# A change to a kernel

A Trainium2 kernel in raw Bass. Each change is traced through the code before it is run; then its result is given, and at the end why.

## The inputs

From the reference program:

~~~python
D_MODEL = 1024
BATCH = 1
SEQ = 512
DEPTH = 2
D_MIX = D_MODEL
A_WIDTH = D_MIX // 2
B_WIDTH = D_MIX - A_WIDTH
A_HEADS = 4
A_HEAD_DIM = A_WIDTH // A_HEADS
CHUNK = 128
B_HEADS = 4
B_VAL_DIM = B_WIDTH // B_HEADS
B_KEY_DIM = B_VAL_DIM // 2
QK_WIDTH = B_HEADS * B_KEY_DIM
GATE_RANK = 16
GATE_NORMALIZER = 16.0
N_IN = 2 * A_WIDTH + 2 * QK_WIDTH + 2 * B_WIDTH + 2 * GATE_RANK
D_FF = 2816
CONV_WIDTH = 3
EPS = 1e-6
kernel_name = "hybrid_gmlp_gla_convffn_encoder"
_drawn_inputs = setup_inputs
def setup_inputs(seed: int = 0) -> dict:
    key = jax.random.key(seed)
    ks = jax.random.split(key, 20)
    f32 = jnp.float32
    nrm = lambda k, shape, scale: jax.random.normal(k, shape, f32) * scale
    return {
        "x": nrm(ks[0], (BATCH, SEQ, D_MODEL), 1.0),
        "g_mix": 1.0 + nrm(ks[1], (DEPTH, D_MODEL), 0.02),
        "w_in": nrm(ks[2], (DEPTH, D_MODEL, N_IN), D_MODEL ** -0.5),
        "w_s": nrm(ks[3], (DEPTH, A_HEADS, CHUNK, CHUNK), CHUNK ** -0.5),
        "b_s": 1.0 + nrm(ks[4], (DEPTH, A_HEADS, CHUNK), 0.1),
        "ln_g": 1.0 + nrm(ks[5], (DEPTH, A_HEADS, A_HEAD_DIM), 0.02),
        "ln_b": nrm(ks[6], (DEPTH, A_HEADS, A_HEAD_DIM), 0.02),
        "w_gate_f": nrm(ks[7], (DEPTH, GATE_RANK, QK_WIDTH), GATE_RANK ** -0.5),
        "b_gate_f": nrm(ks[8], (DEPTH, QK_WIDTH), 0.1),
        "w_gate_b": nrm(ks[9], (DEPTH, GATE_RANK, QK_WIDTH), GATE_RANK ** -0.5),
        "b_gate_b": nrm(ks[10], (DEPTH, QK_WIDTH), 0.1),
        "g_gla": 1.0 + nrm(ks[11], (DEPTH, B_HEADS, B_VAL_DIM), 0.02),
        "w_out": nrm(ks[12], (DEPTH, D_MIX, D_MODEL), D_MIX ** -0.5),
        "g_ffn": 1.0 + nrm(ks[13], (DEPTH, D_MODEL), 0.02),
        "w_up": nrm(ks[14], (DEPTH, D_MODEL, 2 * D_FF), D_MODEL ** -0.5),
        "conv_w": nrm(ks[15], (DEPTH, CONV_WIDTH, 2 * D_FF), CONV_WIDTH ** -0.5),
        "conv_b": nrm(ks[16], (DEPTH, 2 * D_FF), 0.02),
        "w_down": nrm(ks[17], (DEPTH, D_FF, D_MODEL), D_FF ** -0.5),
        "g_final": 1.0 + nrm(ks[18], (D_MODEL,), 0.02),
    }
def setup_inputs(seed=0):
    import zlib
    import numpy as np
    out = dict(_drawn_inputs(seed))
    spreads = {}
    factors = {'ln_g': 4.7,
     'ln_b': 4.745,
     'b_gate_f': 3.6,
     'b_gate_b': 3.343,
     'g_gla': 5.315,
     'g_ffn': 2.988,
     'conv_b': 3.093,
     'g_final': 2.906}
    for name, (base, spread) in spreads.items():
        noise = np.random.default_rng([zlib.crc32(name.encode()), seed]).standard_normal(out[name].shape)
        drawn = base * np.exp(spread * noise) if base else spread * noise
        out[name] = __import__('jax').numpy.asarray(drawn.astype(out[name].dtype))
    for name, factor in factors.items():
        out[name] = (out[name] * factor).astype(out[name].dtype)
    return out
~~~

## The kernel

This version passes the check below. Parts that the changes do not touch are left out, as marked.

~~~python
from contextlib import ExitStack
import concourse.bass as bass
from concourse import mybir
F32 = mybir.dt.float32
F32R = mybir.dt.float32r
U32 = mybir.dt.uint32
ALU = mybir.AluOpType
AXIS = mybir.AxisListType
ACT = mybir.ActivationFunctionType
P = 128
D, S, DEPTH = 1024, 512, 2
KT = D // P
CH = S // P
HEADS, DK = 4, 64
# ... lines 15 to 17 left out
H = S // 2
# ... lines 19 to 39 left out
PART_QUADS = (range(0, FIRST_QUADS), range(FIRST_QUADS, FIRST_QUADS + KP), range(FIRST_QUADS + KP, QUADS))
# ... lines 41 to 58 left out
def unit_of(q, i):
    return QUAD_UNIT[q] + (FIRST_ORDER.index(i) if q == 0 else i)
# ... lines 61 to 76 left out
def wide(i, half):
    return N_WIDE + 2 * WIDE_ORDER.index(i) + half
SECOND = RING - 1
MIXER_LOADS = 5
LOADS = [MIXER_LOADS + 2 + FULL_PARTS * (2 if j == RING - 1 else 1) for j in range(RING)]
# ... lines 82 to 87 stand in the diff
        + ["ffn_spread"])
NSIDE = len(SIDE)
PAIRED = {f"score_{d}{h}": (2 * h + "fb".index(d) + 2) % RING for h in range(4) for d in "fb"}
PAIRED |= {f"z{t}": (t + 3) % RING for t in range(4)}
# ... lines 92 to 94 left out
X_GROUPS = ((0,), (1,), (2,), (3,), (4, 5), (6, 7))
W_PARTS = (slice(0, 2 * P), slice(2 * P, 4 * P), slice(4 * P, SLAB))
def encoder(nc, xT, slabs, rank_w, gate_w, gate_b, spatial_w, spatial_b, ln_gb, gains, gla_gain, conv, consts, outT):
    with ExitStack() as ctx:
        def sb(name, shape, dt=F32):
            return ctx.enter_context(nc.sbuf_tensor(name, shape, dt))
        def sem(name):
            return ctx.enter_context(nc.semaphore(name))
# ... lines 103 to 105 left out
        with (nc.sbuf_tensor("m_hi", [P, KP * 3 * H], F32R) as m_hi,
              nc.sbuf_tensor("m_lo", [P, KP * 3 * H], F32R) as m_lo):
# ... lines 108 to 132 left out
        rstdT = sb("rstdT", [P, S])
        ssq = sb("ssq", [P, S])
# ... lines 135 to 142 left out
        gains_sb = sb("gains_sb", [P, (2 * DEPTH + 1) * KT])
# ... lines 144 to 147 left out
        ones = ones_r[:, :].bitcast(F32)
        eps = sb("eps", [P, 1])
        std = sb("std", [P, CH])
        rstd = sb("rstd", [P, CH])
# ... lines 152 to 160 left out
        ident, after = (consts_sb[:, i * P:(i + 1) * P] for i in range(2))
        def slot(i, n=1):
            return arena[:, i * S:(i + n) * S]
        kT, qT = [slot(0), slot(1)], [slot(2), slot(3)]
        A = [slot(h) for h in range(4)]
        keT = [slot(4 + t) for t in range(4)]
        kend = [slot(c) for c in range(4)]
# ... lines 168 to 174 stand in the diff
        vb = [slot(16 + t) for t in range(4)]
        mt = vb
        state = arena[:, 20 * S:23 * S].rearrange("p (s d r e) -> p s d r e", s=3, d=2, r=2)
        z = [slot(i) for i in range(4)]
        t_raw, pair_raw = slot(2, 2)[:, 0:3 * H], slot(20, 2)
        t1_raw = mixer_sb[:, SLAB:2 * SLAB]
        m_pair_raw = [slot(16, 2), slot(18, 2), slot(20, 2), slot(16, 2)]
        m_raw, m1_raw = va[:, 0:3 * H], va[:, 2 * S:4 * S]
# ... lines 183 to 186 left out
        p5_copy, p1_copy, u2_copy = slot(20), slot(21), slot(22)
# ... lines 188 to 194 left out
        raw0, raw1, raw2 = [raw(0), slot(4, 2)], [raw(1), slot(6, 2)], [raw(2), mixer_sb[:, 0:SLAB]]
# ... lines 196 to 198 left out
        ffn_sq = [slot(0), slot(1)]
        acc = [ctx.enter_context(nc.psum_tensor(f"acc{i}", [P, S], F32)) for i in range(RING)]
# ... lines 201 to 206 left out
        ssq_part = side_banks[2][:, :]
        side_at = {name: i for i, name in enumerate(SIDE)}
        def side(name):
            return side_banks[PAIRED[name] if name in PAIRED else side_at[name] % RING]
# ... lines 211 to 216 stand in the diff
                return (feat_hi if hi else feat_lo)[:, k * S:(k + 1) * S]
            return (feat2_hi if hi else feat2_lo)[:, (k - 4) * S:(k - 3) * S]
        def rank_part(lo):
            return rank_split[:, :].rearrange("p (k copy two r) -> p k copy two r", k=KT, copy=2, two=2)[:, :, :, lo, :]
        def rank_of(L):
            raw = rank_raw[:, bass.ds(L * RW, RW)].rearrange("p (k r) -> p k r", k=KT)
            return raw.unsqueeze(2).broadcast_to([P, KT, 2, 2 * RANK])
        def xg_out(m):
            return slot(12 + m)
# ... lines 226 to 235 left out
        side_ready = sem("side_ready")
        scored = [sem("scored_even"), sem("scored_odd")]
        o_summed = sem("o_summed")
        ones_set = sem("ones_set")
        rank_hi_done, rank_lo_done = sem("rank_hi_done"), sem("rank_lo_done")
        xg_hi_done, xg_ready = sem("xg_hi_done"), sem("xg_ready")
# ... lines 242 to 248 stand in the diff
        softplus_done, negative_done, cum_done = sem("softplus_done"), sem("negative_done"), sem("cum_done")
        total_done = sem("total_done")
        cum_exp_done = sem("cum_exp_done")
        end_exp_done = sem("end_exp_done")
# ... lines 253 to 269 left out
        final_done, out_stored = sem("final_done"), sem("out_stored")
        half_ready, x_half_done = sem("half_ready"), sem("x_half_done")
        sq_half_done, ssq_half_done = sem("sq_half_done"), sem("ssq_half_done")
# ... lines 273 to 278 left out
        s3_added = [sem(f"s3_added{i}") for i in range(2)]
        s4_added = [sem(f"s4_added{i}") for i in range(2)]
        s2_loaded = [sem(f"s2_loaded{i}") for i in range(2)]
        s2_added = [sem(f"s2_added{i}") for i in range(2)]
# ... lines 283 to 288 stand in the diff
                                                      sem("t_raw_done"))
        t_hi_done, t_ready = sem("t_hi_done"), sem("t_ready")
        t1_hi_done, t1_ready = sem("t1_hi_done"), sem("t1_ready")
        copied = sem("copied")
# ... lines 293 to 311 left out
        def load_x(eng, g):
            first, n = X_GROUPS[g][0], len(X_GROUPS[g])
# ... lines 314 to 318 left out
        def _(sp):
            def low_of(L, unit):
                sp.wait_ge(lo_done, L * NU + (unit + 1 + RING))
            def load_slab(L, n, j):
                sp.dma_start(raw(j), block_of(L * NS + n)).then_inc(raw_loaded[j], 16)
            def load_first(L, j):
                sp.wait_ge(lo_done, L * NU + (j + 1))
                load_slab(L, j, j)
            def load_wide(L):
                for t in range(2):
                    sp.wait_ge(z_ready[t], L * 2 + 2)
                sp.dma_start(two(wide_raw[2]), wide_block(L, 0)).then_inc(third_loaded, 16)
                low_of(L, N_VB + 1)
                sp.dma_start(two(wide_raw[0]), wide_block(L, 0)).then_inc(first_loaded, 16)
                low_of(L, N_VB + 3)
                sp.dma_start(two(wide_raw[1]), wide_block(L, 1)).then_inc(wide_loaded, 16)
                low_of(L, wide(S2_, 1))
                sp.wait_ge(s4_made, 16 * L + 16)
                sp.dma_start(two(wide_raw[2]), wide_block(L, 2)).then_inc(third_loaded, 16)
                low_of(L, wide(S4_, 1))
                sp.wait_ge(third_added, 48 * L + 48)
                sp.dma_start(two(wide_raw[1]), wide_block(L, 3)).then_inc(wide_loaded, 16)
# ... lines 341 to 348 left out
            def load_a21(L, q):
                sp.dma_start(raw1[PARITY[q]], block(L, q, 1)).then_inc(a21_loaded[PARITY[q]], 16)
            def load_a11(L, q):
                sp.dma_start(raw0[PARITY[q]], block(L, q, 0)).then_inc(a11_loaded[PARITY[q]], 16)
            def load_a12(L, q):
                sp.dma_start(raw2[PARITY[q]], block(L, q, 2)).then_inc(a12_loaded[PARITY[q]], 16)
            def load_a22(L, q):
                sp.dma_start(raw(3), block(L, q, 3)).then_inc(a22_loaded, 16)
            def load_s2(L, q):
                sp.dma_start(s2_raw[PARITY[q]], block(L, q, 0)).then_inc(s2_loaded[PARITY[q]], 16)
            def load_down(L, d, m):
                source = block_of(L * NS + (DOWN_SLAB[d] + m))
                if d and m < SECOND:
                    sp.dma_start(second[m], source).then_inc(second_loaded[m], 16)
                else:
                    sp.dma_start(raw(m % RING), source).then_inc(raw_loaded[m % RING], 16)
            def load_first_part(L):
# ... lines 366 to 373 left out
                sp.dma_start(raw(2), block(L, 0, 2)).then_inc(a12_again, 16)
# ... lines 375 to 378 left out
                sp.wait_ge(t1_ready, (L * 2 + 2) * KP)
                sp.wait_ge(t_raw_done, (L * 2 + 2) * KP)
# ... lines 381 to 409 left out
            def load_next_first(L, d):
                first = PART_QUADS[d][-1] + 1
# ... lines 412 to 416 left out
            def load_quads(L, d):
                first, last = PART_QUADS[d][0], PART_QUADS[d][-1]
# ... lines 419 to 470 left out
            sp.dma_start(rank_raw[:, 0:DEPTH * RW], rank_w).then_inc(rank_loaded, 16)
            load_first(0, 2)
            load_first(0, 3)
            with sp.Fori(0, DEPTH) as L:
                with sp.If(L > 0):
                    for j in range(RING):
                        load_first(L, j)
                with sp.If(L < 1):
                    sp.dma_start(consts_sb[:, :], consts).then_inc(vec_loaded, 16)
                    sp.dma_start(gla_sb[:, :], gla_gain).then_inc(vec_loaded, 16)
                    sp.dma_start(conv_sb[:, :], conv).then_inc(vec_loaded, 16)
                    sp.dma_start(gate_b_sb[:, :], gate_b).then_inc(vec_loaded, 16)
                for dst, src in (
                        (gate_sb[:, :], gate_w[bass.ds(L, 1), :, :].rearrange("o p n -> (o p) n")),
                        (spatial_sb[:, :], spatial_w[bass.ds(L, 1), :, :].rearrange("o p n -> (o p) n")),
                        (spatial_b_sb[:, :], spatial_b[bass.ds(L, 1), :].broadcast_to([P, HEADS * P])),
                        (ln_sb[:, :], ln_gb[bass.ds(L, 1), :].broadcast_to([P, 2 * HEADS * P]))):
                    sp.dma_start(dst, src).then_inc(par_loaded, 16)
# ... lines 489 to 492 left out
                load_first_part(L)
                for d in range(1, LAST + 1):
                    load_quads(L, d)
# ... lines 496 to 506 stand in the diff
        @block.gpsimd
        def _(pool):
            pool.memset(ones, 1.0).then_inc(ones_set, 1)
# ... lines 510 to 537 left out
            def combine(L, k):
# ... lines 539 to 544 left out
                pool.tensor_tensor(t2, b22, t1, ALU.add).then_inc(t2_done, 1)
                pool.wait_ge(t2_done, (2 * L + 1) * KP + (k + 1))
                pool.tensor_tensor(t_raw[:, H:2 * H], b11, t2, ALU.subtract)
                pool.tensor_tensor(t_raw[:, 2 * H:3 * H], b21, t2, ALU.subtract).then_inc(t_raw_done, 1)
            def combine_first(L, k):
# ... lines 550 to 556 left out
                pool.tensor_tensor(t2, b22, t1, ALU.add).then_inc(t2_done, 1)
                pool.wait_ge(t2_done, 2 * L * KP + (k + 1))
                pool.tensor_tensor(m_raw[:, H:2 * H], b11, t2, ALU.subtract)
                pool.tensor_tensor(m_raw[:, 2 * H:3 * H], b21, t2, ALU.subtract).then_inc(t_raw_done, 1)
            def begin_s2(L):
                pool.wait_ge(third_loaded, 32 * L + 16)
                pool.dma_start(two(wide_raw[2]), wide_block(L, 2), accum_op=ALU.add).then_inc(third_added, 16)
            def end_s2(L):
                pool.wait_ge(third_added, 48 * L + 16)
                pool.dma_start(two(wide_raw[2]), wide_block(L, 3), accum_op=ALU.add).then_inc(third_added, 16)
            def wide_s3(L):
                low_done(L * NU + wide(A11_, 1))
                pool.dma_start(two(wide_raw[0]), wide_block(L, 2), accum_op=ALU.add).then_inc(s3_made, 16)
            def wide_s4(L):
                low_done(L * NU + wide(A12_, 1))
                pool.wait_ge(third_added, 48 * L + 32)
                pool.dma_start(wide_raw[1], wide_raw[2], accum_op=ALU.add).then_inc(s4_made, 16)
            def wide_s1(L):
                pool.wait_ge(third_loaded, 32 * L + 32)
                pool.dma_start(two(wide_raw[2]), wide_block(L, 3), accum_op=ALU.add).then_inc(third_added, 16)
# ... lines 577 to 610 left out
            def add_s1(L, q):
                has_come(a21_loaded, L, q)
                pool.dma_start(raw1[PARITY[q]], block_of(L * NS + QUAD_SLAB[q] + 3),
                               accum_op=ALU.add).then_inc(s1_added[PARITY[q]], 16)
            def add_s2(L, q):
                has_come(s2_loaded, L, q)
                has_come(s1_added, L, q)
                pool.dma_start(s2_raw[PARITY[q]], raw1[PARITY[q]], accum_op=ALU.add).then_inc(s2_added[PARITY[q]], 16)
            def add_s3(L, q):
                low_done(L * NU + unit_of(q, A11_))
                pool.dma_start(raw0[PARITY[q]], block_of(L * NS + QUAD_SLAB[q] + 1),
                               accum_op=ALU.add).then_inc(s3_added[PARITY[q]], 16)
            def add_s4(L, q):
                low_done(L * NU + unit_of(q, A12_))
                has_come(s2_added, L, q)
                pool.dma_start(raw2[PARITY[q]], s2_raw[PARITY[q]], accum_op=ALU.add).then_inc(s4_added[PARITY[q]], 16)
            def first_s4(L):
                has_come(s2_added, L, 0)
                pool.wait_ge(a12_again, 16 * (L + 1))
                pool.dma_start(raw(2), s2_raw[PARITY[0]], accum_op=ALU.add).then_inc(s4_added[PARITY[0]], 16)
# ... lines 631 to 648 left out
            for L in range(DEPTH):
# ... lines 650 to 675 left out
                for d in range(LAST + 1):
# ... lines 677 to 680 left out
                    for m in range(KT):
                        if d == LAST and m == RING:
                            break
                        low(L, DOWN_UNIT[d] + m, second[m] if d and m < SECOND else raw(m % RING))
                        if d < LAST and m == 3:
                            add_s1(L, last + 1)
# ... lines 687 to 692 stand in the diff
                w = slice(j * SLAB, (j + 1) * SLAB)
                act.activation(w_hi[:, w], w_raw[:, w], ACT.Copy).then_inc(hi_done, 1)
            def gain_hi(m, r, n=S):
                act.activation(xg_hi[:, bass.ds(m * S, n)], x[:, bass.ds(m * S, n)], ACT.Copy,
                               scale=gains_sb[:, bass.ds(r * KT + m, 1)]).then_inc(xg_hi_done, 1)
            def square(m, r, buffer, of=sq):
                act.activation(of[buffer], x[:, bass.ds(m * S, S)], ACT.Square).then_inc(sq_done, 1)
            def emit(m, j, r, x_count, final_norm_after, of=sq):
# ... lines 701 to 707 left out
                if final_norm_after:
                    with act.If(r < 2 * DEPTH):
                        gain_hi(m, r)
            def root(name, done, count, r_ap, scale, n):
                act.wait_ge(side_ready, count)
                act.activation(r_ap, side(name)[:, 0:n], ACT.Sqrt, bias=eps[:, 0:1], scale=scale).then_inc(done, 1)
            act.dma_start(gains_sb[:, :], gains).then_inc(gains_loaded, 16)
# ... lines 715 to 718 left out
            def rank_hi(L):
                act.activation(rank_part(0), rank_of(L), ACT.Copy).then_inc(rank_hi_done, 1)
# ... lines 721 to 725 left out
            def split_part(j, part):
# ... lines 727 to 731 left out
                act.activation(w_hi[:, w], w_raw[:, w],
                               ACT.Copy).then_inc(hi_part[j] if part < 2 else hi_done, 1)
# ... lines 734 to 759 left out
            with act.Fori(0, DEPTH) as L:
                def acc_at(n):
                    act.wait_ge(acc_ready, L * NU + n)
                def side_wait(name):
                    act.wait_ge(side_ready, L * NSIDE + (side_at[name] + 1))
                def high(unit, source):
                    act.wait_ge(acc_ready, L * NU + (unit_before(unit) + 1))
                    act.activation(weights(unit)[0], source, ACT.Copy).then_inc(hi_done, counted(unit))
# ... lines 768 to 770 left out
                def high_value(s):
                    acc_at(s + 1)
                    act.wait_ge(raw_loaded[s], 16 * (L * LOADS[s]) + 16 * 2)
                    act.activation(weights(N_VB + s)[0], raw(s), ACT.Copy).then_inc(hi_done, counted(N_VB + s))
# ... lines 775 to 777 left out
                def high_after_values(i, half, here, made, each, group):
                    act.wait_ge(group_used, L * 3 + group)
                    act.wait_ge(made, 16 * each * L + 16)
                    act.activation(weights(wide(i, half))[0], wide_raw[here][:, half * SLAB:(half + 1) * SLAB],
                                   ACT.Copy).then_inc(hi_done, 1)
# ... lines 783 to 789 left out
                def first_high(k):
                    act.wait_ge(t_raw_done, L * 2 * KP + (k + 1))
                    act.activation(m_hi[:, k * 3 * H:(k + 1) * 3 * H], m_raw, ACT.Copy,
                                   scale=-1.0).then_inc(t_hi_done, 1)
# ... lines 794 to 805 left out
                for t in range(4):
# ... lines 807 to 810 left out
                    act.activation(softplus[t], softplus[t], ACT.Exp, scale=-1.0).then_inc(softplus_done, 1)
                high_value(3)
                first_high(1)
                for t in range(CH):
                    act.wait_ge(softplus_done, L * 12 + (2 * t + 2))
                    act.activation(softplus[t], softplus[t], ACT.Ln, bias=ones[:, 0:1]).then_inc(softplus_done, 1)
# ... lines 817 to 868 left out
                def high_gated(h):
                    side_wait(f"turned{h}")
                    act.activation(featT(True, h), side(f"turned{h}")[:, :], ACT.Copy,
                                   scale=gla_sb[:, bass.ds(L * HEADS + h, 1)]).then_inc(feat_hi_done, 1)
# ... lines 873 to 914 left out
                act.activation(o_std[:, :], o_sum[:, :], ACT.Sqrt, bias=eps[:, 0:1],
                               scale=1.0 / P).then_inc(o_std_done, 1)
# ... lines 917 to 939 left out
                def t_high(k):
# ... lines 941 to 943 left out
                    act.activation(t_hi[:, k * 3 * H:(k + 1) * 3 * H], t_raw, ACT.Copy,
                                   scale=-1.0).then_inc(t_hi_done, 1)
                def out_gain(m):
# ... lines 947 to 951 left out
                    act.activation(y[m % 2][:, 0:n], x[:, m * S:m * S + n], ACT.Copy,
                                   scale=gains_sb[:, bass.ds((L * 2 + 1) * KT + m, 1)]).then_inc(gain_copied, 1)
# ... lines 954 to 1007 left out
                def quad_step(d, q):
                    first, last = PART_QUADS[d][0], PART_QUADS[d][-1]
# ... lines 1010 to 1136 left out
                act.activation(ln_std[:, 0:1], ones[:, 0:1], ACT.Sqrt)
                for m in range(KT):
                    if m in TAIL:
                        with act.If(L < DEPTH - 1):
# ... lines 1141 to 1143 left out
            def square_half(half, m):
                n = half * len(TAIL) + TAIL.index(m)
                act.wait_ge(x_half_done, n + 1)
                if half == 0:
                    act.wait_ge(ssq_added, 2 * DEPTH * KT + m - 1)
                act.activation(sq[m % 2][:, HALVES[half]], x[:, m * S:(m + 1) * S][:, HALVES[half]],
# ... lines 1150 to 1164 stand in the diff
                w = bass.ds(m * S, S)
                dve.wait_ge(xg_hi_done, r * KT + m + 1)
                dve.scalar_tensor_tensor(out=xg_lo[:, w], in0=x[:, w], scalar=gains_sb[:, bass.ds(r * KT + m, 1)],
                                         in1=xg_hi[:, w].bitcast(F32), op0=ALU.mult,
                                         op1=ALU.subtract).then_inc(xg_ready, 1)
            def add_square(m, r, buffer, of=sq):
                dve.wait_ge(sq_done, r * KT + m + 1)
                if m == 0:
                    dve.tensor_copy(ssq_part, of[buffer]).then_inc(ssq_added, 1)
                else:
                    dve.wait_ge(ssq_added, r * KT + m)
                    dve.tensor_tensor(ssq_part if m < KT - 1 else ssq[:, :], ssq_part, of[buffer],
                                      ALU.add).then_inc(ssq_added, 1)
            def token_scale(r):
                dve.wait_ge(stdT_done, r + 1)
                dve.reciprocal(rstdT[:, :], rstdT[:, :]).then_inc(rstdT_done, 1)
            def token_scale_on_partitions(L):
                dve.wait_ge(std_done, L + 1)
                dve.reciprocal(rstd[:, :], std[:, :]).then_inc(rstd_done, 1)
# ... lines 1184 to 1203 left out
            with dve.Fori(0, DEPTH) as L:
                def acc_at(n):
                    dve.wait_ge(acc_ready, L * NU + n)
                def side_wait(name):
                    dve.wait_ge(side_ready, L * NSIDE + (side_at[name] + 1))
# ... lines 1209 to 1212 left out
                dve.tensor_tensor(rankT[:, :], side("rankT")[:, :], rstdT[:, :],
                                  ALU.mult).then_inc(rankT_done, 1)
                with dve.If(L < DEPTH - 1):
                    rank_lo(L + 1)
                for t in range(2):
                    acc_at(N_K + t + 1)
                    dve.tensor_tensor(kT[t], acc[t][:, :], rstdT[:, :], ALU.mult).then_inc(kT_done, 1)
                def first_low(k):
                    w = slice(k * 3 * H, (k + 1) * 3 * H)
                    dve.wait_ge(t_hi_done, L * 2 * KP + (k + 1))
                    dve.scalar_tensor_tensor(out=m_lo[:, w], in0=m_raw, scalar=-1.0, in1=m_hi[:, w].bitcast(F32),
                                             op0=ALU.mult, op1=ALU.subtract).then_inc(t_ready, 1)
                for t in range(2):
                    acc_at(N_Q + t + 1)
                    dve.scalar_tensor_tensor(out=qT[t], in0=acc[2 + t][:, :], scalar=DK ** -0.5, in1=rstdT[:, :],
                                             op0=ALU.mult, op1=ALU.mult).then_inc(qT_done, 1)
# ... lines 1229 to 1236 left out
                for t in range(4):
                    dve.wait_ge(softplus_done, L * 12 + (8 + t + 1))
                    dve.wait_ge(negative_done, L * 4 + (t + 1))
                    for c in range(CH):
                        first, last = c * P, (c + 1) * P - 1
                        w = slice(first, last + 1) if t < 2 else slice(last, first - 1 if c else None, -1)
                        dve.tensor_tensor_scan(side(f"z{t}")[:, w], side(f"z{t}")[:, w], softplus[t][:, w], 0.0,
                                               ALU.add, ALU.subtract).then_inc(cum_done, 1)
                first_low(2)
                dve.wait_ge(qT_done, L * 2 + 2)
                for t in range(4):
                    dve.wait_ge(cum_exp_done, L * 12 + (3 * t + 2))
                    dve.tensor_tensor(qd[t], qd[t], qT[t % 2], ALU.mult).then_inc(qk_done, 1)
                    dve.tensor_tensor(ki[t], ki[t], kT[t % 2], ALU.mult).then_inc(qk_done, 1)
                first_low(3)
                for t in range(4):
                    dve.wait_ge(end_exp_done, L * 16 + 4 * (t + 1))
                    dve.tensor_tensor(keT[t], side(f"z{t}")[:, :], kT[t % 2], ALU.mult).then_inc(keT_done, 1)
# ... lines 1255 to 1257 left out
                def add_va(t, products, before, n):
# ... lines 1259 to 1261 left out
                    dve.tensor_tensor(vt, vt, acc[2 + t % 2][:, :], ALU.add).then_inc(va_added, 1)
                def add_g(t, products, bank):
                    acc_at(N_WIDE + 2 * products)
                    dve.wait_ge(kept, L * 8 + 8)
                    dve.scalar_tensor_tensor(out=g[t], in0=acc[bank][:, :], scalar=-1.0, in1=g[t],
                                             op0=ALU.mult, op1=ALU.subtract).then_inc(g_added, 1)
# ... lines 1268 to 1275 left out
                for s in range(1, 3):
                    side_wait(f"state{s}")
                    dve.wait_ge(state_done, L * 9 + (1 + 4 * (s - 1)))
                    for dr in range(4):
                        chunk = s if dr < 2 else CH - 1 - s
                        dve.scalar_tensor_tensor(out=state[:, s, dr // 2, dr % 2, :],
# ... lines 1282 to 1284 left out
                                                 op0=ALU.mult, op1=ALU.add).then_inc(state_done, 1)
# ... lines 1286 to 1454 left out
                def first_rest():
# ... lines 1456 to 1463 left out
                    for t, bank, copy, added in ((1, 1, p5_copy, c22_added), (0, 0, p1_copy, c21_added)):
                        dve.scalar_tensor_tensor(out=y_of[:, 1, :, t, :], in0=halves(acc[bank][:, :]), scalar=-1.0,
                                                 in1=halves(copy), op0=ALU.mult, op1=ALU.subtract).then_inc(added, 1)
                    scale(0, 1)
                def scale(q, j):
                    for added in ((c21_added, c22_added) if j % 2 else (c11_added, c12_added)):
                        dve.wait_ge(added, quad_at(q) + 1)
                    dve.tensor_tensor(y[j], y[j], rstdT[:, :], ALU.mult).then_inc(scaled[j], 1)
                def taps(q, j):
                    coef = ((L * FT + (2 * q + j // 2)) * 2 + j % 2) * 4
                    dve.wait_ge(centred[j], quad_at(q) + 1)
                    for tap, to, of in ((0, z[j][:, 1:S], y[j][:, 0:S - 1]),
                                        (2, z[j][:, 0:S - 1], y[j][:, 1:S])):
                        dve.scalar_tensor_tensor(out=to, in0=of,
                                                 scalar=conv_sb[:, bass.ds(coef + tap, 1)], in1=to,
                                                 op0=ALU.mult, op1=ALU.add).then_inc(tapped[j], 1)
                        dve.wait_ge(tapped[j], quad_at(q) * 2 + (tap // 2 + 1))
                def gate(q, b):
                    dve.wait_ge(silu_made[b], quad_at(q) + 1)
                    dve.tensor_tensor(gated[b], silu_of[b], z[2 * b + 1], ALU.mult).then_inc(gate_made[b], 1)
# ... lines 1484 to 1577 left out
                def last_down(m):
                    down_add(DOWN_UNIT[LAST], m)
                    if m in TAIL:
                        gain_lo(m, L * 2 + 2)
                    add_square(m, L * 2 + 2, m % 2)
                    if m not in TAIL:
                        with dve.If(L < DEPTH - 1):
                            gain_lo(m, L * 2 + 2)
                for m in range(KT):
                    if m in TAIL:
                        with dve.If(L < DEPTH - 1):
                            last_down(m)
                    else:
                        last_down(m)
            def add_half(half, m):
                w = HALVES[half]
# ... lines 1594 to 1636 stand in the diff
            def three(out, w_pair, a_pair, first, last):
                (wh, wl), (ah, al) = w_pair, a_pair
                pe.matmul(out, wh, ah, start=first, stop=False)
                pe.matmul(out, wh, al, start=False, stop=False)
# ... lines 1641 to 1648 left out
            def project(j, source, blocks=KT, ready=None, unit=None):
                for k in range(blocks):
                    if ready is not None:
                        pe.wait_ge(ready[0], ready[1] + (k + 1))
                    last = three(acc[j][:, :], w_block(j, k * P) if unit is None else weights(unit, k * P, P),
# ... lines 1654 to 1666 left out
            def token_sums(name, r):
# ... lines 1668 to 1671 left out
                last.then_inc(side_ready, 1)
            def keep_busy(products):
                for _ in range(products):
                    pe.matmul(side_banks[3][:, 0:P], ones, ones, start=True, stop=True)
            def spread(name, d):
                pe.matmul(side(name)[:, :], ones[:, :], d, start=True, stop=True).then_inc(side_ready, 1)
# ... lines 1678 to 1680 left out
            for L in range(DEPTH):
# ... lines 1682 to 1720 left out
                last.then_inc(side_ready, 1)
# ... lines 1722 to 1734 left out
                def values():
                    for n, s in enumerate(VALUE_ORDER):
                        slab_wait(N_VB + s)
                        for kk in range(2):
                            k = 2 * s + kk
                            first, last_k = n == 0 and kk == 0, n == RING - 1 and kk == 1
# ... lines 1741 to 1790 left out
                def score_pair(pair):
# ... lines 1792 to 1795 left out
                    for c in range(CH):
                        early, late = slice(c * P, c * P + DK), slice(c * P + DK, (c + 1) * P)
                        every = slice(c * P, (c + 1) * P)
# ... lines 1799 to 1892 left out
                def product(bank, unit, moving, first, pairs=range(KP), ready=None):
                    slab_wait(unit)
                    for k in pairs:
                        if ready is not None:
                            pe.wait_ge(*ready(k))
                        for r in range(2):
# ... lines 1899 to 1901 left out
                            pe.matmul(out, wh, xh, start=(first and k == 0 and r == 0), stop=False,
                                      skip_group_check=True)
                            pe.matmul(out, wh, xl, start=False, stop=False, skip_group_check=True)
                            last = pe.matmul(out, wl, xh, start=False, stop=(k == KP - 1),
                                             skip_group_check=True)
# ... lines 1907 to 1944 left out
                def up_products(d, q):
                    quads = L * QUADS + q
                    own, other = bank_of(q)
# ... lines 1948 to 1967 left out
                def down_products(d, tiles):
# ... lines 1969 to 1972 left out
                    own, other = bank_of(PART_QUADS[d][-1])
# ... lines 1974 to 1981 left out
                    for k, j in order:
# ... lines 1983 to 1987 left out
                        last = three(acc[j][:, :], weights(n + j, k * P, P), feat(k), k == 0, k == blocks - 1)
# ... lines 1989 to 1995 left out
                for d in range(LAST + 1):
# ... lines 1997 to 1999 left out
                    down_products(d, KT if d < LAST or L < DEPTH - 1 else TAIL[0])
            def half_tile(half, m, blocks):
                j, w = m % RING, HALVES[half]
                n = (DEPTH - 1) * NU + DOWN_UNIT[LAST] + m
                if half == 0:
                    pe.wait_ge(lo_done, n + 1 + RING)
                pe.wait_ge(x_done, (DEPTH - 1) * NX + 3 * KT + m + 2 * half - RING + 1 + RING)
                for k in blocks:
                    last = three(half_bank(half, m)[:, w], w_block(j, k * P), (feat(k)[0][:, w], feat(k)[1][:, w]),
# ... lines 2009 to 2036 stand in the diff
    import concourse.bacc as bacc
    from concourse.bass_utils import run_bass_kernel_spmd
    ins = [np.asarray(a) for a in (x, g_mix, w_in, w_s, b_s, ln_g, ln_b, w_gate_f, b_gate_f, w_gate_b, b_gate_b,
# ... lines 2040 to 2043 left out
    def channel_major(w, rows, col):
        t = len(rows) // P
        out = np.zeros((P, SLAB), f32)
        out[:, :t * P] = w[rows.start:rows.stop, col:col + P].reshape(t, P, P).transpose(1, 0, 2).reshape(P, t * P)
# ... lines 2048 to 2051 left out
    def token_major(w, s, col):
        return w[2 * s * P:2 * (s + 1) * P, col:col + S].reshape(2, P, S).transpose(1, 0, 2).reshape(P, SLAB)
    def wide_major(w, odd, half, col):
        rows = w.reshape(KP, 2, P, -1)[2 * half:2 * half + 2, odd, :, col:col + S]
# ... lines 2056 to 2060 left out
    every = range(0, D)
# ... lines 2062 to 2069 left out
        for first in range(FIRST_TILES - KT, FT, KT):
# ... lines 2071 to 2105 left out
~~~

## The check

Each version is built for the chip and then run in the instruction-level simulator with its race detector on. The run must end, and the outputs must be finite and agree with the reference within bounds. A version can fail by a data race, a semaphore race, a deadlock, NaN or inf, wrong values, a read of memory that it has not written, or a refusal by the build. The simulator fills memory that was never written with NaN and refuses most reads of bytes that still belong to an earlier tile. The race detector takes semaphore waits and drains, with what follows from them, as order. Queue order serves between TensorE's matmuls and transposes, except in the row-tile case below; on another engine it does not order a compute instruction's write after an earlier compute instruction's read, whatever the distance. It also counts as data races, when nothing orders them, two engines on one PSUM bank and 32-partition quadrant, reads included; two matmuls from different row tiles of one tiling mode into one bank and quadrant; and two Pool instructions in which different Q7 cores both read or both write the same 16 partitions, the cores being counted from each operand's start partition. A wait on an engine's compute instruction covers its earlier compute instructions. Most reads of SBUF or PSUM bytes last written under another tensor's name are refused, padding included.

## Change 1, to the kernel above

~~~diff
--- before.py
+++ after.py
@@ -82,6 +82,7 @@
 COPIES = 4
 HALVES = (slice(0, S // 2), slice(S // 2, S))
 TAIL = (KT - 2, KT - 1)
+POOL_FINAL = ((KT - 2, KT - 1), (KT - 4, KT - 3))
 SIDE = (["rankT", "spread", "sum"]
         + [f"keys{c}" for c in range(4)] + [f"state{s}" for s in range(3)]
         + [f"mix{h}" for h in range(4)] + [f"turned{h}" for h in range(4)]
@@ -168,7 +169,6 @@
         osq = keT
         softplus = [slot(12 + t) for t in range(4)]
         qd = [slot(8 + t) for t in range(4)]
-        diag = slot(11)
         ki = [slot(12 + t) for t in range(4)]
         g = ki
         sq = [slot(12 + i) for i in range(8)]
@@ -211,6 +211,7 @@
         def half_bank(half, m):
             return acc[(m + 2 * half) % RING]
         last_sum = [acc[3], acc[2]]
+        spread_again = [acc[3][:, 0:H], acc[2][:, 0:H]]
         last_spread = [side_banks[1][:, HALVES[0]], side_banks[0][:, HALVES[1]]]
         def featT(hi, k):
             if k < 4:
@@ -242,7 +243,6 @@
         sq_done, ssq_added = sem("sq_done"), sem("ssq_added")
         std_done, rstd_done = sem("std_done"), sem("rstd_done")
         stdT_done, rstdT_done = sem("stdT_done"), sem("rstdT_done")
-        diag_done = sem("diag_done")
         kT_done, qT_done = sem("kT_done"), sem("qT_done")
         rankT_done = sem("rankT_done")
         z_ready = [sem("z_ready_even"), sem("z_ready_odd")]
@@ -283,6 +283,7 @@
         a12_again, gain_copied = sem("a12_again"), sem("gain_copied")
         first_loaded, wide_loaded, third_loaded = sem("first_loaded"), sem("wide_loaded"), sem("third_loaded")
         third_added, s3_made, s4_made = sem("third_added"), sem("s3_made"), sem("s4_made")
+        half_scaled, half_spread, pool_final = sem("half_scaled"), sem("half_spread"), sem("pool_final")
         kept, va_added, g_added = sem("kept"), sem("va_added"), sem("g_added")
         second_loaded = [sem(f"second_loaded{m}") for m in range(SECOND)]
         pair_scaled, t1_raw_done, t2_done, t_raw_done = (sem("pair_scaled"), sem("t1_raw_done"), sem("t2_done"),
@@ -496,11 +497,14 @@
                     load_downs(L, d)
             def store(half, first, n):
                 w = HALVES[half]
-                sp.wait_ge(final_done, half * KT + first + n)
+                if first in POOL_FINAL[half]:
+                    sp.wait_ge(pool_final, 2 * half + 2)
+                else:
+                    sp.wait_ge(final_done, half * (KT - 2) + first + n - (2 if first > POOL_FINAL[half][0] else 0))
                 sp.dma_start(outT[first * P:(first + n) * P, w].rearrange("(k p) s -> p k s", p=P),
                              slot(12 + first, n).rearrange("p (k s) -> p k s", k=n)[:, :, w]
                              ).then_inc(out_stored, 16)
-            stores = [(0, m, 2) for m in range(0, KT, 2)] + [(1, 0, 2), (1, 2, 2), (1, 4, 2), (1, 6, 1), (1, 7, 1)]
+            stores = [(0, m, 2) for m in (0, 2, 6, 4)] + [(1, 0, 2), (1, 4, 2), (1, 2, 2), (1, 6, 1), (1, 7, 1)]
             for half, first, n in stores:
                 store(half, first, n)
             sp.wait_ge(out_stored, 16 * len(stores))
@@ -687,6 +691,13 @@
                         if d < LAST and m == 5:
                             add_s2(L, last + 1)
                 low_slabs(at + NU - RING, at + NU)
+            for half in range(2):
+                for n, m in enumerate(POOL_FINAL[half]):
+                    out = xg_out(m)[:, HALVES[half]]
+                    pool.wait_ge(half_scaled, 2 * half + n + 1)
+                    if n == 0:
+                        pool.wait_ge(half_spread, half + 1)
+                    pool.tensor_tensor(out, out, rstdT[:, HALVES[half]], ALU.mult).then_inc(pool_final, 1)
         @block.scalar
         def _(act):
             def split_hi(j):
@@ -1150,15 +1161,29 @@
                                ACT.Square).then_inc(sq_half_done, 1)
             def root_half(half):
                 c = slice(half * CH // 2, (half + 1) * CH // 2)
-                act.wait_ge(side_ready, DEPTH * NSIDE + 2 * half + 1)
+                act.wait_ge(side_ready, DEPTH * NSIDE + 3 * half + 1)
                 act.activation(std[:, c], last_sum[half][:, c], ACT.Sqrt, bias=eps[:, 0:1],
                                scale=1.0 / D).then_inc(std_done, 1)
+            def scale_half(half, m):
+                col = 2 * DEPTH * KT + m
+                act.activation(xg_out(m)[:, HALVES[half]], x[:, m * S:(m + 1) * S][:, HALVES[half]], ACT.Copy,
+                               scale=gains_sb[:, col:col + 1]).then_inc(half_scaled, 1)
+            def copy_spread(half):
+                act.wait_ge(side_ready, DEPTH * NSIDE + 3 * half + 3)
+                act.activation(rstdT[:, HALVES[half]], spread_again[half], ACT.Copy).then_inc(half_spread, 1)
             square_half(0, TAIL[0])
             square_half(0, TAIL[1])
+            act.wait_ge(ssq_half_done, 1)
+            for m in POOL_FINAL[0]:
+                scale_half(0, m)
             square_half(1, TAIL[0])
             root_half(0)
+            for m in POOL_FINAL[1]:
+                scale_half(1, m)
             square_half(1, TAIL[1])
+            copy_spread(0)
             root_half(1)
+            copy_spread(1)
         @block.vector
         def _(dve):
             def gain_lo(m, r):
@@ -1594,43 +1619,37 @@
                 dve.wait_ge(half_ready, half * len(TAIL) + TAIL.index(m) + 1)
                 x_half = x[:, m * S:(m + 1) * S][:, w]
                 dve.tensor_tensor(x_half, x_half, half_bank(half, m)[:, w], ALU.add).then_inc(x_half_done, 1)
-            def add_square_half(half, m):
+            def add_square_half(half):
                 w = HALVES[half]
-                n = half * len(TAIL) + TAIL.index(m)
-                dve.wait_ge(sq_half_done, n + 1)
-                if n == 0:
+                dve.wait_ge(sq_half_done, 2 * half + 1)
+                if half == 0:
                     dve.wait_ge(ssq_added, (2 * DEPTH + 1) * KT - 2)
-                total_sq = ssq if m == TAIL[1] else ssq_part
-                dve.tensor_tensor(total_sq[:, w], ssq_part[:, w], sq[m % 2][:, w], ALU.add).then_inc(ssq_half_done, 1)
-            def diagonal(half):
+                dve.tensor_tensor(ssq[:, w], ssq_part[:, w], sq[TAIL[0] % 2][:, w], ALU.add).then_inc(ssq_half_done, 1)
+            def last_scale(half):
                 c = slice(half * CH // 2, (half + 1) * CH // 2)
                 dve.wait_ge(std_done, DEPTH + half + 1)
                 dve.reciprocal(rstd[:, c], std[:, c]).then_inc(rstd_done, 1)
-                dve.wait_ge(rstd_done, DEPTH + half + 1)
-                dve.tensor_tensor(diag[:, HALVES[half]].rearrange("p (c i) -> p c i", c=CH // 2),
-                                  ident.unsqueeze(1).broadcast_to([P, CH // 2, P]),
-                                  rstd[:, c].unsqueeze(2).broadcast_to([P, CH // 2, P]),
-                                  ALU.mult).then_inc(diag_done, 1)
             def finish(half, m):
                 w = HALVES[half]
                 col = 2 * DEPTH * KT + m
-                dve.wait_ge(side_ready, DEPTH * NSIDE + 2 * half + 2)
+                dve.wait_ge(side_ready, DEPTH * NSIDE + 3 * half + 2)
                 dve.scalar_tensor_tensor(out=xg_out(m)[:, w], in0=x[:, m * S:(m + 1) * S][:, w],
                                          scalar=gains_sb[:, col:col + 1], in1=last_spread[half],
                                          op0=ALU.mult, op1=ALU.mult).then_inc(final_done, 1)
-            for half, m in ((0, TAIL[0]), (0, TAIL[1]), (1, TAIL[0])):
-                add_half(half, m)
-                add_square_half(half, m)
-            diagonal(0)
+            own = [[m for m in range(KT) if m not in POOL_FINAL[half]] for half in range(2)]
+            add_half(0, TAIL[0])
+            add_square_half(0)
+            add_half(0, TAIL[1])
+            add_half(1, TAIL[0])
+            add_square_half(1)
+            last_scale(0)
             add_half(1, TAIL[1])
-            finish(0, 0)
-            add_square_half(1, TAIL[1])
-            for m in range(1, 4):
+            for m in own[0][:3]:
                 finish(0, m)
-            diagonal(1)
-            for m in range(4, KT):
+            last_scale(1)
+            for m in own[0][3:]:
                 finish(0, m)
-            for m in range(KT):
+            for m in own[1]:
                 finish(1, m)
         @block.tensor
         def _(pe):
@@ -2009,28 +2028,43 @@
                                  k == 0, k == KT - 1)
                 if blocks[-1] == KT - 1:
                     last.then_inc(half_ready, 1)
-            def token_sums_half(half):
-                pe.wait_ge(ssq_half_done, 2 * half + 2)
+            def sums_begin(half):
+                pe.wait_ge(ssq_half_done, half + 1)
+                if half == 0:
+                    pe.wait_ge(x_half_done, 2)
+                for i in range(CH // 2):
+                    c = half * CH // 2 + i
+                    pe.matmul(last_sum[half][:, c:c + 1], ssq[:, c * P:(c + 1) * P], ones[:, 0:1],
+                              start=(i == 0), stop=False, skip_group_check=True)
+            def sums_end(half):
+                pe.wait_ge(sq_half_done, 2 * half + 2)
                 for c in range(half * CH // 2, (half + 1) * CH // 2):
-                    last = pe.matmul(last_sum[half][:, c:c + 1], ssq[:, c * P:(c + 1) * P], ones[:, 0:1],
+                    last = pe.matmul(last_sum[half][:, c:c + 1], sq[TAIL[1] % 2][:, c * P:(c + 1) * P], ones[:, 0:1],
+                                     start=False, stop=True, skip_group_check=True)
+                last.then_inc(side_ready, 1)
+            def spread_half(half, out):
+                pe.wait_ge(rstd_done, DEPTH + half + 1)
+                for i in range(CH // 2):
+                    c = half * CH // 2 + i
+                    last = pe.matmul(out[half][:, i * P:(i + 1) * P], rstd[:, c:c + 1].broadcast_to([P, P]), ident,
                                      start=True, stop=True)
                 last.then_inc(side_ready, 1)
-            def spread_half(half):
-                pe.wait_ge(diag_done, half + 1)
-                pe.matmul(last_spread[half], ones[:, :], diag[:, HALVES[half]],
-                          start=True, stop=True).then_inc(side_ready, 1)
             every = list(range(KT))
             half_tile(0, TAIL[0], every)
             half_tile(0, TAIL[1], every)
             half_tile(1, TAIL[0], every)
             half_tile(1, TAIL[1], every[:2])
-            token_sums_half(0)
-            half_tile(1, TAIL[1], every[2:])
-            spread_half(0)
-            keep_busy(6)
-            token_sums_half(1)
-            keep_busy(6)
-            spread_half(1)
+            sums_begin(0)
+            sums_end(0)
+            half_tile(1, TAIL[1], every[2:6])
+            sums_begin(1)
+            half_tile(1, TAIL[1], every[6:])
+            spread_half(0, last_spread)
+            spread_half(0, spread_again)
+            sums_end(1)
+            keep_busy(2)
+            spread_half(1, last_spread)
+            spread_half(1, spread_again)
 def kernel(x, g_mix, w_in, w_s, b_s, ln_g, ln_b, w_gate_f, b_gate_f, w_gate_b, b_gate_b,
            g_gla, w_out, g_ffn, w_up, conv_w, conv_b, w_down, g_final):
     import numpy as np
~~~

### Trace

1. Hunks in order:
   - `POOL_FINAL` = ((6,7),(4,5)) is added. `diag` (slot 11) and `diag_done` go.
   - `spread_again` = acc[3], acc[2], columns 0–255.
   - New semaphores are `half_scaled`, `half_spread` and `pool_final`.
   - SP: the `store` waits and the store order change.
   - Pool: four in-place multiplies on slots 18, 19 (half 0) and 16, 17 (half 1) by `rstdT`.
   - ACT: `side_ready` targets go to 3 per half. `scale_half` and `copy_spread` are added.
   - DVE: one `add_square_half` per half, `last_scale` without the diagonal, `finish` on six tiles per half.
   - PE: `sums_begin`/`sums_end`, `spread_half` through `ident`, and the last half tile cut into blocks 0–1, 2–5 and 6–7.

2. Arithmetic of the sum. `ssq[:, w]` = `ssq_part` + sq[0], so it covers tiles 0–6. Tile 7 enters through `sums_end`, whose stationary operand is `sq[TAIL[1] % 2]` = sq[1]. Together these are all eight tiles.
   - Half 0: column 0 of acc[3] is written with start=True and column 1 with start=False. The Trainium skill's PSUM page says first_mm clears the bits of the whole bank and that a later matmul overwrites where the bit is clear. So column 1 overwrites, and both columns then have their bits set.
   - `sums_end(0)` adds to both.
   - Half 1 does the same in acc[2], columns 2 and 3. Between its begin and end, PE writes acc[1], side bank 1 and acc[3], never acc[2], so no foreign start clears its bits.

3. Who held these banks? `half_bank` gives (0,6) acc[2], (0,7) acc[3], (1,6) acc[0], (1,7) acc[1]. `sums_begin(0)` waits `x_half_done` 2, so DVE has read both acc[2] and acc[3]. This also serves `sums_begin(1)`.

4. The cut tile (1,7): `every[:2]`, `[2:6]`, `[6:]`. Start is only at k=0 and stop only at k=7. `half_ready` is raised only by the piece ending in 7, giving 4. Nothing else writes acc[1] between the pieces.

5. Spread: out[m,n] = sum over k of rstd[k,c]·ident[k,n] = rstd[n,c], in columns i*P onward. That is the per-token scale on every partition, as ones times the diagonal gave. The stationary operand is a [P,1] column read with a zero free step. Its partition step is still one row, so the partition rule holds. The declaration of `consts_sb` is left out, so the dtype of `ident` is not printed. Both matmuls use start=True on disjoint columns, and clearing bits leaves data alone.

6. Does `spread_again` collide with the reader of `last_sum`? ACT reads acc[3] in `root_half(0)` and raises `std_done`. DVE waits for it and raises `rstd_done`, and PE waits for D+1 before writing acc[3]. Half 1 has the same chain with D+2 on acc[2]. `copy_spread(0)` reads acc[3] after +3, and PE never returns to that bank. DVE's `finish(0,…)` reads side bank 1 while PE writes side bank 0 or 3. `add_square_half` reads side bank 2, which PE does not touch here.

7. `side_ready` beyond DEPTH*NSIDE: sums_end(0) 1, last_spread 2, spread_again 3, sums_end(1) 4, then 5 and 6. `root_half` waits 1 and 4, `finish` 2 and 5, `copy_spread` 3 and 6. All match.

8. Is there a cycle?
   - DVE: add(0,6), sq wait 1, add(0,7), add(1,6), sq wait 3, `last_scale(0)`, add(1,7), three finishes, `last_scale(1)`, the rest.
   - ACT: squares 1 and 2, wait `ssq_half_done` 1, scales 6 and 7, square 3 (`x_half_done` 3), root 0, scales 4 and 5, square 4, copy 0, root 1, copy 1.
   - PE at `sums_begin(1)` waits `ssq_half_done` 2, which needs square 3. ACT issues that before root 0, and its input tile (1,6) is already done on PE. Square 4 needs add(1,7), which needs `half_ready` 4, raised before PE waits on `rstd_done`. DVE reaches add(1,7) after root 0, which needs only +1. Copy 0 needs +3, given before `sums_end(1)`, and `sums_end(1)` needs square 4, already issued by ACT. The order drains.

9. Reuse of sq and output slots: sq[0] is slot 12 and sq[1] slot 13, the outputs of tiles 0 and 1. `finish(0,1)` writes slot 13, columns 0–255, after +2, and `sums_end(0)` read them before +1. `finish(1,1)` writes after +5 and its reader ended at +4. Slot 12's reader is `add_square_half`, whose `ssq_half_done` PE awaited before those counts. These DVE writes are therefore ordered by semaphores, not by queue order. With `diag` gone, slot 11 has no tail user.

10. `scale_half` now writes slots 16–19 earlier than `finish` did. Could an older reader remain? ACT waits `ssq_half_done` 1, which needs square 1, `x_half_done` 1, `half_ready` 1, and so PE's tile (0,6). That tile waited `lo_done` n+1+RING, and earlier down products had waited for the split weights and features. The chain covers low splits and earlier DVE work. Squares of the last norm use m%2, slots 12 and 13 only. Some FFN slot names are in left-out lines, yet their products precede the same down sums. The x it reads: tiles 6 and 7 half 0 are covered by square(0,7)'s wait for 2, and tiles 4 and 5 by DVE's program position before `x_half_done`, a wait on which covers its earlier instructions.

11. `rstdT` overwritten by `copy_spread(0)`: the last printed readers are DVE's `scale(q, j)`. The +3 count rests on `rstd_done` D+1 from DVE, which covers them. Half 1 is overwritten later still, and Pool reads only the matching half after `half_spread` 1 or 2.

12. Pool: `half_scaled` reaches 1, 2, 3, 4 for tiles (0,6), (0,7), (1,4), (1,5). The waits 2*half+n+1 match. Operands are SBUF only, as required of Pool, and all start on partition 0, so each Q7 core keeps its own rows. ACT's PSUM copy brings the spread to SBUF first.

13. Stores: own[0] = 0–5 gives `final_done` 1–6, and own[1] = 0,1,2,3,6,7 gives 7–12. Waits for half 0 are 2, 4, pool 2, 6. For half 1: tile 0 waits 8, tile 4 waits pool 4, tile 2 waits 10, tile 6 waits 6+6+1-2 = 11, tile 7 waits 12. Each matches, and the eight stores cover both halves of every tile once plus the split pair.

14. Forecast: no printed line leaves a fault. The riskiest new accesses are the early ACT writes to slots 16–19, closed by `act.wait_ge(ssq_half_done, 1)` and its chain, and the zero-step stationary operand, whose acceptance by the builder is not shown. A pass is expected.

Verdict before the run: it passes the check (chance of passing: 86 in 100).

### Result

The version passed the check. It also gave the right result on a Trainium2 chip.

## Why change 1 passed

A near version failed with a data race:

~~~text
PsumBankConflict: PSUM bank conflict (core 0): PE WRITE(acc3) and the earlier DVE READ(acc3) both use PSUM bank 3, partitions 0-31, and nothing orders them: the earlier instruction is DVE instruction #921 and engine PE is only synchronized with DVE instructions through #920.
Prior Instruction I-7110 : DVE TensorTensor wait:S[half_ready]>=2 out=[dt.float32@x_set+3584:[[4096, 128], [1, 256]]] in=[dt.float32@x_set+3584:[[4096, 128], [1, 256]], dt.float32@acc3_set:[[512, 128], [1, 256]]] op=AluOpType.add  update:S[x_half_done]++1
[cut]
~~~

From that version to this one (the hunks that bear on the fault; 6 others are left out):

~~~diff
--- before.py
+++ after.py
@@ -2028,20 +2029,23 @@
                 if blocks[-1] == KT - 1:
                     last.then_inc(half_ready, 1)
-            def token_sums_half(half):
-                chunks = range(half * CH // 2, (half + 1) * CH // 2)
+            def sums_begin(half):
                 pe.wait_ge(ssq_half_done, half + 1)
-                for c in chunks:
+                if half == 0:
+                    pe.wait_ge(x_half_done, 2)
+                for i in range(CH // 2):
+                    c = half * CH // 2 + i
                     pe.matmul(last_sum[half][:, c:c + 1], ssq[:, c * P:(c + 1) * P], ones[:, 0:1],
-                              start=True, stop=False, skip_group_check=True)
+                              start=(i == 0), stop=False, skip_group_check=True)
+            def sums_end(half):
                 pe.wait_ge(sq_half_done, 2 * half + 2)
-                for c in chunks:
+                for c in range(half * CH // 2, (half + 1) * CH // 2):
                     last = pe.matmul(last_sum[half][:, c:c + 1], sq[TAIL[1] % 2][:, c * P:(c + 1) * P], ones[:, 0:1],
                                      start=False, stop=True, skip_group_check=True)
                 last.then_inc(side_ready, 1)
-            def spread_half(half):
+            def spread_half(half, out):
                 pe.wait_ge(rstd_done, DEPTH + half + 1)
                 for i in range(CH // 2):
                     c = half * CH // 2 + i
-                    last = pe.matmul(last_spread[half][:, i * P:(i + 1) * P], rstd[:, c:c + 1].broadcast_to([P, P]), ident,
+                    last = pe.matmul(out[half][:, i * P:(i + 1) * P], rstd[:, c:c + 1].broadcast_to([P, P]), ident,
                                      start=True, stop=True)
                 last.then_inc(side_ready, 1)
~~~

`sums_begin(0)` writes acc[3], the bank `half_bank(0, 7)` gave to tile 7's first half. DVE reads that bank in `add_half(0, TAIL[1])`, now issued after `add_square_half(0)`. So `ssq_half_done` 1 does not cover the read. `pe.wait_ge(x_half_done, 2)` does: the second increment belongs to that add.

The near version's `token_sums_half(0)` waited only `ssq_half_done` before its first matmul; `sq_half_done` 2 came later, and is raised by ACT for its square, after the write. The message names DVE #921, a read of acc3 with `wait:S[half_ready]>=2` at `x_set+3584`, which is 7 × 512: `add_half(0, 7)`. PE was synchronized through #920, likely the ssq add. The added wait is what differs. The deciding rule, that two engines on one PSUM bank and quadrant need an order, is in the message and on the skill's PSUM page.

The near version also used `start=True` for both columns. By the PSUM page the second start clears the first column's bit, so the later add would overwrite it. This was not run to a value; `start=(i == 0)` removes it. The doubled spread lets ACT copy acc[3] and acc[2] while DVE reads the side banks, all counted by `side_ready` in threes.

The trace in hindsight. The forecast was right. Step 3 decided it: `x_half_done` 2 covers DVE's reads of acc[2] and acc[3]. Step 2 closed the cleared-bits risk that the near version carried. Step 6 kept ACT's copy off the bank that `finish` reads.

Step 13 is false in "the eight stores": the list has 4 for half 0 and 5 for half 1, nine in all. Its wait values recount correctly.

Steps 10 and 11 rested partly on left-out lines for older users of slots 16 to 19 and of `rstdT`. The pass settles those for the checker, and the right result on the chip agrees. It also settles step 5's doubts, the dtype of `ident` and the zero-step stationary operand.

To carry over. When matmuls into a reused PSUM bank are moved earlier, or the reader's add is moved after the instruction whose semaphore PE awaits, check that PE's wait before the first write covers the bank's last read. When two columns of one bank accumulate in interleaved order, check that only the first matmul there starts.
